# A change to a kernel

A Trainium2 kernel in Tile for eight cores. Each change is traced through the code before it is run; then its result is given, and at the end why.

## The inputs

From the reference program:

~~~python
D_MODEL = 1024
BATCH = 1
SEQ = 512
DEPTH = 2
N_MIXERS = 2
HEAD_DIM = 128
N_MAIN_HEADS = 12
N_MEM_HEADS = 4
N_MEM = 256
INNER = (N_MAIN_HEADS + N_MEM_HEADS) * HEAD_DIM
MAIN_W = N_MAIN_HEADS * HEAD_DIM
MEM_W = N_MEM_HEADS * HEAD_DIM
RET_KEY_DIM = HEAD_DIM // 2
BLOCK_Q = 128
RET_CHUNK = 128
ROPE_BASE = 10000.0
EPS = 1e-6
NEG = -1e30
FOX_IN = 3 * MAIN_W + N_MAIN_HEADS + MEM_W + INNER
RET_IN = 2 * N_MAIN_HEADS * RET_KEY_DIM + MAIN_W + MEM_W + INNER
N_FOX = len(range(0, DEPTH, N_MIXERS))
N_RET = len(range(1, DEPTH, N_MIXERS))
kernel_name = "fox_retention_interleaved_hybrid"
_drawn_inputs = setup_float32
def setup_float32(seed: int = 0) -> dict:
    key = jax.random.key(0)
    ks = jax.random.split(key, 10)
    f32 = jnp.float32
    x = jax.random.normal(ks[0], (BATCH, SEQ, D_MODEL), f32)
    mem = jax.random.normal(ks[1], (BATCH, N_MEM, D_MODEL), f32)
    norm_g = 1.0 + 0.02 * jax.random.normal(ks[2], (DEPTH, D_MODEL), f32)
    fox_w_in = jax.random.normal(ks[3], (N_FOX, D_MODEL, FOX_IN), f32) * D_MODEL ** -0.5
    fox_b_f = 3.0 + 0.5 * jax.random.normal(ks[4], (N_FOX, N_MAIN_HEADS), f32)
    ret_w_in = jax.random.normal(ks[5], (N_RET, D_MODEL, RET_IN), f32) * D_MODEL ** -0.5
    mem_norm_g = 1.0 + 0.02 * jax.random.normal(ks[6], (D_MODEL,), f32)
    w_mem_kv = jax.random.normal(ks[7], (DEPTH, D_MODEL, 2 * MEM_W), f32) * D_MODEL ** -0.5
    w_out = jax.random.normal(ks[8], (DEPTH, INNER, D_MODEL), f32) * INNER ** -0.5
    final_norm_g = 1.0 + 0.02 * jax.random.normal(ks[9], (D_MODEL,), f32)
    return {"x": x, "mem": mem, "norm_g": norm_g, "fox_w_in": fox_w_in, "fox_b_f": fox_b_f,
            "ret_w_in": ret_w_in, "mem_norm_g": mem_norm_g, "w_mem_kv": w_mem_kv,
            "w_out": w_out, "final_norm_g": final_norm_g}
def setup_float32(seed=0):
    import zlib
    import numpy as np
    out = dict(_drawn_inputs(seed))
    spreads = {}
    factors = {'norm_g': 2.703, 'mem_norm_g': 8.0, 'final_norm_g': 2.846}
    for name, (base, spread) in spreads.items():
        noise = np.random.default_rng([zlib.crc32(name.encode()), seed]).standard_normal(out[name].shape)
        drawn = base * np.exp(spread * noise) if base else spread * noise
        out[name] = __import__('jax').numpy.asarray(drawn.astype(out[name].dtype))
    for name, factor in factors.items():
        out[name] = (out[name] * factor).astype(out[name].dtype)
    return out
def setup_inputs():
    return {k: jnp.asarray(v).astype(jnp.bfloat16) for k, v in setup_float32(0).items()}
~~~

## The kernel

This version passes the check below.

~~~python
import numpy as np
import concourse.bass as bass
from concourse import mybir
from concourse.kernels.custom_comms.subchip_allgather import logical_to_physical_core_id
from concourse.libnrt import PhysicalAddress, get_dma_mask_from_physical
F = mybir.ActivationFunctionType
A = mybir.AluOpType
X = mybir.AxisListType.X
BF = mybir.dt.bfloat16
HF = mybir.dt.float16
F32 = mybir.dt.float32
ALL = [list(range(8))]
NH = 12
EPS = 1e-6
NEG = -1e30
CS = 64.0
def input_shard_spec():
    return {}
def _ret_tables():
    half = 32
    pos = np.arange(512, dtype=np.float64)
    inv = 1.0 / (10000.0 ** (np.arange(half) / half))
    ang = inv[:, None] * pos[None, :]
    cos = np.concatenate([np.cos(ang), np.cos(ang)], 0)
    sin = np.concatenate([-np.sin(ang), np.sin(ang)], 0)
    tabs = np.zeros((NH, 64, 4, 512), np.float32)
    for h in range(NH):
        lg = np.log1p(-np.exp2(-5.0 - h))
        gq = np.exp(lg * (pos - 256.0))
        gk = np.exp(-lg * (pos - 256.0)) * 64.0 ** -0.5
        tabs[h, :, 0] = cos * gq
        tabs[h, :, 1] = sin * gq
        tabs[h, :, 2] = cos * gk
        tabs[h, :, 3] = sin * gk
    return tabs
def _sel_tables():
    sel = np.zeros((8, NH, 2, 128), np.float32)
    for pid in range(8):
        g, par = pid // 2, pid % 2
        sel[pid, 3 * g + 2 * par, 0] = CS
        sel[pid, 3 * g + 1, 1] = CS
    return sel
def _mask_tables():
    tab = np.zeros((2, 128, 1280), np.float32)
    r = np.arange(128)
    for p in range(2):
        rows = (p * 128 + r, (3 - p) * 128 + r)
        tab[p, :, 0:256] = np.where(np.arange(256)[None, :] <= rows[0][:, None], 0.0, NEG)
        tab[p, :, 256:512] = np.where(np.arange(256, 512)[None, :] <= rows[1][:, None], 0.0, NEG)
        for i, (jb, j) in enumerate(((0, 0), (0, 1), (1, 0), (1, 1), (2, 1), (3, 1))):
            tab[p, :, 512 + i * 128 : 640 + i * 128] = (jb * 128 + r)[:, None] <= rows[j][None, :]
    return tab
def kernel(tc, ins, outs):
    import ml_dtypes
    nc = tc.nc
    out = outs[0]
    sel_d = nc.inline_tensor(_sel_tables().astype(np.float16), name="sel_tab")
    ret_d = nc.inline_tensor(_ret_tables().astype(ml_dtypes.bfloat16), name="ret_tab")
    mask_d = nc.inline_tensor(_mask_tables().astype(ml_dtypes.bfloat16), name="mask_tab")
    perm_np = np.zeros((128, 128), np.float32)
    for i in range(128):
        perm_np[i ^ 32, i] = 1.0
    perm_d = nc.inline_tensor(perm_np.astype(ml_dtypes.bfloat16), name="perm_tab")
    W1, W2, WKV, WO = ins["fox_w_in"], ins["ret_w_in"], ins["w_mem_kv"], ins["w_out"]
    with (
        tc.sbuf_pool(name="const", bufs=1) as cst,
        tc.sbuf_pool(name="work", bufs=1) as wk,
        tc.sbuf_pool(name="rot", bufs=3) as rot,
        tc.psum_pool(name="ps", bufs=2) as ps,
        tc.manual_schedule(engines={mybir.EngineType.PE, mybir.EngineType.Activation, mybir.EngineType.DVE}),
    ):
        LNEXP, SILU = "natural_log_exp_and_others", "silu_and_others"
        gst1 = cst.tile([16, 128], BF, name="gst1")
        nc.sync.dma_start(out=gst1[:], in_=ins["norm_g"].rearrange("l (a p) -> (l a) p", p=128))
        xT = wk.tile([128, 8, 512], BF, name="xT", tag="bigF")
        nc.scalar.preload_act_table_set(LNEXP)
        for a, b in ((0, 4), (4, 8)):
            nc.scalar.dma_start_transpose(out=xT[:, a:b, :], in_=ins["x"][0, :, 128 * a : 128 * b])
        wf = wk.tile([128, 8, NH], BF, name="wf")
        gst2 = cst.tile([16, 128], BF, name="gst2")
        nc.sync.dma_start(out=wf[:], in_=ins["fox_w_in"][0, :, 4608:4620].rearrange("(a p) c -> p a c", p=128))
        bfc = cst.tile([NH, 1], BF, name="bfc")
        with nc.allow_non_contiguous_dma(reason="tiny columns"):
            nc.sync.dma_start(out=bfc[:], in_=ins["fox_b_f"].rearrange("o h -> h o"))
        nc.sync.dma_start(out=gst2[0:8, :], in_=ins["mem_norm_g"].rearrange("(a p) -> a p", p=128))
        nc.sync.dma_start(out=gst2[8:16, :], in_=ins["final_norm_g"].rearrange("(a p) -> a p", p=128))
        pid = nc.sync.partition_id()
        grp, par = pid // 2, pid % 2
        hm = grp * 3 + par * 2
        hs = grp * 3 + 1
        ppid = nc.tensor.partition_id()
        ppar = ppid % 2
        psel = (ppid // 2 + 1) // 2 % 2
        slot = (ppar * 128, 128 - ppar * 128)
        qrow = (ppar * 128, 384 - ppar * 128)
        def wtile(name, cols, tag=None):
            return wk.tile([128, 8, cols], BF, name=name, tag=tag or name)
        def wload(dst, src, off, n):
            nc.sync.dma_start(out=dst, in_=src[:, bass.ds(off, n)].rearrange("(a p) c -> p a c", p=128))
        V1, K1, Q1, QM1, Z1 = 3072, 1536, 0, 4620, 5132
        wv1 = wtile("wv1", 256)
        wload(wv1[:], W1[0], (grp * 3 + par) * 128 + V1, 256)
        wk1 = wtile("wk1", 256, "w4a")
        wload(wk1[:], W1[0], (grp * 3 + par) * 128 + K1, 256)
        wq1 = wtile("wq1", 256, "w4b")
        wload(wq1[:], W1[0], (grp * 3 + par) * 128 + Q1, 256)
        mt = cst.tile([128, 1280], BF, name="mt")
        nc.sync.dma_start(out=mt[:], in_=mask_d[bass.ds(par, 1), :, :].rearrange("o p c -> (o p) c"))
        sel = cst.tile([NH, 2, 128], HF, name="sel")
        nc.sync.dma_start(out=sel[:], in_=sel_d[bass.ds(pid, 1), :, :, :].rearrange("o h a b -> (o h) a b"))
        mT = wk.tile([128, 8, 256], BF, name="mT")
        nc.sync.dma_start_transpose(out=mT[:], in_=ins["mem"][0])
        wqm1 = wtile("wqm1", 128)
        wload(wqm1[:], W1[0], grp * 128 + QM1, 128)
        wkm = [wtile(f"wkm{l}", 128) for l in range(2)]
        wvm = [wtile(f"wvm{l}", 128) for l in range(2)]
        wz1 = wtile("wz1", 256)
        wload(wz1[:], W1[0], (grp * 3 + par) * 128 + Z1, 256)
        wload(wkm[0][:], WKV[0], grp * 128, 128)
        wload(wvm[0][:], WKV[0], grp * 128 + 512, 128)
        wz1c = wtile("wz1c", 128)
        wload(wz1c[:], W1[0], grp * 128 + Z1 + 1536, 128)
        xres = wk.tile([64, 1024], BF, name="xres")
        nc.sync.dma_start(out=xres[:], in_=ins["x"][0, bass.ds(pid * 64, 64), :])
        wo = [wk.tile([128, 2, 8, 1024], BF, name="wo0", tag="wo"), None]
        def woload(l):
            mainv = WO[l, 0:1536, :].rearrange("(g h p) c -> p g h c", p=128, h=3)
            wv = wo[l][:, 0, :, :].rearrange("p (g q) c -> p g q c", q=2)
            for q in range(2):
                nc.sync.dma_start(out=wv[:, :, q, :], in_=mainv[:, :, 2 * q, :])
            if l == 1:
                nc.sync.dma_start(out=wo[l][:, 1, 4:8, :], in_=WO[l, 1536:2048, :].rearrange("(r p) c -> p r c", p=128))
                nc.sync.dma_start(out=wo[l][:, 1, 0:2, :], in_=mainv[:, 0:2, 1, :])
                return
            nc.sync.dma_start(out=wo[l][:, 1, 0:4, :], in_=mainv[:, :, 1, :])
            nc.sync.dma_start(out=wo[l][:, 1, 4:8, :], in_=WO[l, 1536:2048, :].rearrange("(r p) c -> p r c", p=128))
        woload(0)
        perm = cst.tile([128, 128], BF, name="perm")
        nc.sync.dma_start(out=perm[:], in_=perm_d[:, :])
        V2, K2, Q2, QM2, Z2 = 1536, 768, 0, 3072, 3584
        wq2 = wtile("wq2", 128)
        wk2 = wtile("wk2", 128)
        wload(wkm[1][:], WKV[1], grp * 128, 128)
        wz2 = wtile("wz2", 256)
        tabs = wk.tile([128, 4, 512], BF, name="tabs", tag="w4b")
        wz2c = wtile("wz2c", 128)
        wqm2 = wtile("wqm2", 128)
        wv2 = wtile("wv2", 256, "w4a")
        identf = cst.tile([128, 128], F32, name="identf")
        ident = cst.tile([128, 128], BF, name="ident")
        identh = cst.tile([128, 128], HF, name="identh")
        nmask = cst.tile([128, 128], BF, name="nmask")
        tri1 = cst.tile([128, 128], BF, name="tri1")
        ones_f = cst.tile([128, 128], F32, name="ones_f")
        ones_b = cst.tile([128, 512], BF, name="ones_b")
        epsc = cst.tile([128, 1], F32, name="epsc")
        nc.vector.memset(ones_b[:], 1.0)
        nc.vector.memset(epsc[:], EPS)
        onr = cst.tile([NH, 512], F32, name="onr")
        nc.gpsimd.memset(ones_f[:], 1.0)
        nc.gpsimd.affine_select(out=ident[:], in_=ones_f[:], pattern=[[-1, 128]], compare_op=A.is_equal, fill=0.0, base=0, channel_multiplier=1)
        nc.gpsimd.memset(nmask[:], 0.0)
        nc.gpsimd.affine_select(out=nmask[:], in_=nmask[:], pattern=[[-1, 128]], compare_op=A.is_ge, fill=NEG, base=0, channel_multiplier=1)
        nc.gpsimd.affine_select(out=identh[:], in_=ones_f[:], pattern=[[-1, 128]], compare_op=A.is_equal, fill=0.0, base=0, channel_multiplier=1)
        nc.gpsimd.memset(onr[:], 1.0)
        nc.gpsimd.affine_select(out=identf[:], in_=ones_f[:], pattern=[[-1, 128]], compare_op=A.is_equal, fill=0.0, base=0, channel_multiplier=1)
        nc.gpsimd.affine_select(out=tri1[:], in_=ones_f[:], pattern=[[1, 128]], compare_op=A.is_ge, fill=0.0, base=0, channel_multiplier=-1)
        def warm(n, tag="s"):
            wm = ps.tile([128, 512], F32, name="warm", tag=tag)
            for i in range(n):
                nc.tensor.matmul(wm[:], ones_b[:, 0:128], ones_b[:], start=(i == 0), stop=(i == n - 1))
        warm(4)
        gcol = cst.tile([128, 32], F32, name="gcol")
        def gtrans(i, g):
            gps = ps.tile([128, 16], BF, name="gps", tag="proj")
            nc.tensor.transpose(gps[:], g[:], ident[0:16, 0:16])
            nc.vector.tensor_copy(out=gcol[:, 16 * i : 16 * i + 16], in_=gps[:])
        gtrans(0, gst1)
        warm(6)
        bfu = cst.tile([NH, 1], F32, name="bfu")
        def inv_rms(dst, ssq, n):
            p0 = ssq.shape[0]
            tmp = rot.tile([128, 512], F32, name="lnt", tag="t")
            w = ssq.shape[-1]
            nc.scalar.activation(out=tmp[0:p0, 0:w], in_=ssq, func=F.Ln, scale=1.0 / n, bias=epsc[0:p0, :])
            nc.scalar.activation(out=dst, in_=tmp[0:p0, 0:w], func=F.Exp, scale=-0.5)
        def bcast_mm(hl, cols, name):
            dst = ps.tile([128, 512], F32, name=name, tag="s")
            for b, c in enumerate(cols):
                for i, t in enumerate(hl):
                    nc.tensor.matmul(dst[:, b * 128 : (b + 1) * 128], t[:, bass.ds(c, 1)].to_broadcast([128, 128]), identh[:], start=(b == 0 and i == 0), stop=(b == len(cols) - 1 and i == 1))
            return dst
        def hilo_cols(col, nb, name):
            hi = cst.tile([128, 4], HF, name=name + "h")
            lo = cst.tile([128, 4], HF, name=name + "l")
            nc.vector.tensor_copy(out=hi[:, 0:nb], in_=col)
            nc.vector.tensor_tensor(out=lo[:, 0:nb], in0=col, in1=hi[:, 0:nb], op=A.subtract)
            return hi, lo
        xg = wk.tile([128, 8, 512], HF, name="xg", tag="xg")
        xsq = wk.tile([128, 8, 512], BF, name="xsq", tag="bigA")
        ssx = ps.tile([128, 4], F32, name="ssx", tag="s")
        for k0, k1 in ((0, 4), (4, 8)):
            for k in range(k0, k1):
                nc.vector.tensor_scalar(out=xg[:, k, :], in0=xT[:, k, :], scalar1=gcol[:, k : k + 1], scalar2=None, op0=A.mult)
            for k in range(k0, k1):
                if k % 2 == 0:
                    nc.scalar.square(out=xsq[:, k, :], in_=xT[:, k, :])
                else:
                    nc.vector.tensor_tensor(out=xsq[:, k, :], in0=xT[:, k, :], in1=xT[:, k, :], op=A.mult)
            if k1 == 8:
                fp = ps.tile([128, 4, NH], F32, name="fp", tag="o")
                for b in range(4):
                    for k in range(8):
                        nc.tensor.matmul(fp[:, b, :], xg[:, k, b * 128 : (b + 1) * 128], wf[:, k, :], start=(b == 0 and k == 0), stop=(b == 3 and k == 7))
            for k in range(k0, k1):
                for b in range(4):
                    nc.tensor.matmul(ssx[:, b : b + 1], xsq[:, k, b * 128 : (b + 1) * 128], ones_b[:, 0:1], start=(k == 0 and b == 0), stop=(k == 7 and b == 3))
            if k1 < 8:
                warm(4, "proj")
        rstd1 = cst.tile([128, 4], F32, name="rstd1")
        inv_rms(rstd1[:], ssx[:], 1024.0)
        SC = 128.0 ** -0.5
        def proj_mm(wsl, rhs, n=512):
            p = ps.tile([128, 512], F32, name="pj", tag="proj")
            for k in range(8):
                nc.tensor.matmul(p[:, 0:n], wsl(k), rhs[:, k, 0:n], start=(k == 0), stop=(k == 7))
            return p
        rb1 = cst.tile([128, 512], F32, name="rb1", tag="rb1")
        def evac_scaled(dst, p, sc):
            nc.vector.scalar_tensor_tensor(out=dst, in0=p[:], scalar=sc, in1=rb1[:], op0=A.mult, op1=A.mult)
        v1 = wk.tile([128, 4, 256], HF, name="v1")
        fsb = wk.tile([128, 4, NH], F32, name="fsb")
        def v1_mm(b):
            p = ps.tile([128, 512], F32, name="pv", tag=("proj", "pt")[b % 2])
            for k in range(8):
                nc.tensor.matmul(p[:, 0:256], xg[:, k, b * 128 : (b + 1) * 128], wv1[:, k, :], start=(k == 0), stop=(k == 7))
            return p
        def v1_out(b, p):
            nc.scalar.activation(out=v1[:, b, :], in_=p[:, 0:256], func=F.Copy, scale=rstd1[:, b : b + 1])
        nc.vector.tensor_tensor(out=fsb[:], in0=fp[:], in1=rstd1[:].unsqueeze(2).to_broadcast([128, 4, NH]), op=A.mult)
        fab = wk.tile([NH, 512], F32, name="fab")
        fmn = wk.tile([NH, 512], F32, name="fmn")
        cneg = wk.tile([NH, 512], F32, name="cneg")
        p = v1_mm(0)
        v1_out(0, p)
        gtrans(1, gst2)
        nc.vector.tensor_copy(out=bfu[:], in_=bfc[:])
        fT = ps.tile([NH, 512], F32, name="fT", tag="o")
        for c in range(4):
            nc.tensor.matmul(fT[:, c * 128 : (c + 1) * 128], fsb[:, c, :], identf[:], is_transpose=True, start=(c == 0), stop=(c == 3))
        hl = hilo_cols(rstd1[:], 4, "rb")
        nc.scalar.activation(out=fab[:], in_=fT[:], func=F.Abs, bias=bfu[:])
        nc.scalar.activation(out=fab[:], in_=fab[:], func=F.Exp, scale=-1.0)
        nc.scalar.activation(out=fab[:], in_=fab[:], func=F.Ln, bias=1.0)
        nc.vector.tensor_scalar(out=fmn[:], in0=fT[:], scalar1=bfu[:], scalar2=0.0, op0=A.add, op1=A.min)
        p = v1_mm(1)
        rbp = bcast_mm(hl, range(4), "rbp")
        v1_out(1, p)
        nc.scalar.copy(out=rb1[:], in_=rbp[:])
        for b in range(2, 4):
            v1_out(b, v1_mm(b))
        kT1 = wk.tile([128, 2, 512], HF, name="kT1")
        qT1 = wk.tile([128, 512], HF, name="qT1")
        qs1 = wk.tile([128, 256], HF, name="qs1")
        rb1s = cst.tile([128, 256], F32, name="rb1s", tag="rb1s")
        rsp = bcast_mm(hl, (ppar, 3 - ppar), "rsp")
        nc.scalar.copy(out=rb1s[:], in_=rsp[:, 0:256])
        msq = wk.tile([128, 8, 256], BF, name="msq", tag="bigB")
        mg = wk.tile([128, 8, 256], HF, name="mg", tag="mg")
        for i in range(2):
            nc.scalar.square(out=msq[:, 4 * i : 4 * i + 4, :], in_=mT[:, 4 * i : 4 * i + 4, :])
        nc.vector.tensor_tensor(out=fab[:], in0=fab[:], in1=fmn[:], op=A.subtract)
        nc.vector.tensor_tensor_scan(out=cneg[:], data0=onr[:], data1=fab[:], initial=0.0, op0=A.mult, op1=A.add)
        chi = wk.tile([NH, 512], HF, name="chi")
        clo = wk.tile([NH, 512], HF, name="clo")
        nc.vector.tensor_scalar(out=chi[:], in0=cneg[:], scalar1=1.0 / CS, scalar2=None, op0=A.mult)
        nc.vector.scalar_tensor_tensor(out=clo[:], in0=cneg[:], scalar=1.0 / CS, in1=chi[:], op0=A.mult, op1=A.subtract)
        pk = proj_mm(lambda k: wk1[:, k, bass.ds(slot[0], 128)], xg)
        evac_scaled(kT1[:, 0, :], pk, 1.0)
        for k in range(8):
            nc.vector.tensor_scalar(out=mg[:, k, :], in0=mT[:, k, :], scalar1=gcol[:, 16 + k : 17 + k], scalar2=None, op0=A.mult)
        cb = wk.tile([128, 2, 512], F32, name="cb")
        for h in range(2):
            cp = ps.tile([128, 512], F32, name="cp", tag="pt")
            nc.tensor.matmul(cp[:], sel[:, h, :], chi[:], start=True, stop=False)
            nc.tensor.matmul(cp[:], sel[:, h, :], clo[:], start=False, stop=True)
            nc.scalar.copy(out=cb[:, h, :], in_=cp[:])
        pq = proj_mm(lambda k: wq1[:, k, bass.ds(slot[0], 128)], xg)
        evac_scaled(qT1[:], pq, SC)
        class Fox:
            ps = 0.5
            def __init__(self, h, ib, vget, o, first, last):
                self.h, self.ib, self.nkb, self.vget, self.o, self.first, self.last = h, ib, ib + 1, vget, o, first, last
            def score(self):
                h, ib = self.h, self.ib
                n = self.nkb * 128
                s = ps.tile([128, 512], F32, name="s", tag="s")
                if h == 0:
                    nc.tensor.matmul(s[:, 0:n], qT1[:, ib * 128 : n], kT1[:, 0, 0:n], start=True, stop=False)
                    nc.tensor.matmul(s[:, ib * 128 : n], ident[:], nmask[:], start=False, stop=True)
                else:
                    j = ib // 2
                    nc.tensor.matmul(s[:, 0:n], qs1[:, j * 128 : (j + 1) * 128], kT1[:, 1, 0:n], start=True, stop=False)
                    nc.tensor.matmul(s[:, n - 256 : n], ident[:], mt[:, j * 256 : (j + 1) * 256], start=False, stop=True)
                t = rot.tile([128, 512], F32, name="t", tag="t")
                self.negm = rot.tile([128, 1], F32, name="negm", tag="negm")
                nc.vector.tensor_tensor_reduce(out=t[:, 0:n], in0=s[:, 0:n], in1=cb[:, h, 0:n], scale=-1.0, scalar=3e38, op0=A.add, op1=A.min, accum_out=self.negm[:])
                self.t, self.sgn = t, -1.0
            def exp(self):
                n = self.nkb * 128
                self.p = rot.tile([128, 512], HF, name="p", tag="p")
                self.rs = rot.tile([128, 1], F32, name="rs", tag="rs")
                nc.scalar.activation(out=self.p[:, 0:n], in_=self.t[:, 0:n], func=F.Exp, bias=self.negm[:], scale=self.sgn, accum_out=self.rs[:])
            def norm(self):
                n = self.nkb * 128
                ri = rot.tile([128, 1], F32, name="ri", tag="ri")
                nc.vector.reciprocal(out=ri[:], in_=self.rs[:])
                nc.vector.tensor_scalar(out=self.p[:, 0:n], in0=self.p[:, 0:n], scalar1=ri[:], scalar2=self.ps, op0=A.mult, op1=A.mult)
            def trans(self):
                pt = ps.tile([128, 4, 128], HF, name="pt", tag="pt")
                for kb in range(self.nkb):
                    nc.tensor.transpose(pt[:, kb, :], self.p[:, kb * 128 : (kb + 1) * 128], identh[:])
                self.pts = rot.tile([128, 4, 128], HF, name="pts", tag="pts")
                nc.scalar.copy(out=self.pts[:, 0 : self.nkb, :], in_=pt[:, 0 : self.nkb, :])
            def pv(self):
                for kb in range(self.nkb):
                    nc.tensor.matmul(self.o, self.vget(kb), self.pts[:, kb, :], start=(self.first and kb == 0), stop=(self.last and kb == self.nkb - 1))
        class Mem(Fox):
            def __init__(self, qmT, l, ib, o, first, last):
                self.qmT, self.l, self.ib, self.nkb, self.o, self.first, self.last = qmT, l, ib, 2, o, first, last
                self.vget = lambda kb: vm[l][:, kb, :]
                self.ps = 0.5 if l == 0 else 1.0
            def score(self):
                s = ps.tile([128, 512], F32, name="sm", tag="s")
                nc.tensor.matmul(s[:, 0:256], self.qmT[:, self.ib * 128 : (self.ib + 1) * 128], km[self.l][:], start=True, stop=True)
                self.negm = rot.tile([128, 1], F32, name="negmm", tag="negm")
                nc.vector.tensor_reduce(out=self.negm[:], in_=s[:, 0:256], axis=X, op=A.max, negate=True)
                self.t, self.sgn = s, 1.0
        def exchange(dst, src, inv, pat, stream):
            with tc.collective(replica_groups=ALL, shared_outs=[dst], sems=1, stream=stream) as cc:
                inc = cc.remote_dma_broadcast_einops(dst, src, remote_sem=cc.sems[0], **{inv: pat})
                cc.wait_inc(cc.sems[0], inc, acquire=[dst])
        def a2a(l, t, src):
            r = wk.tile([128, 8, 64], HF, name=f"orcv{l}{t}")
            exchange(r[:], src[:], "rearrange", "R p (S r) -> S p R r", f"a{t}")
            return r
        rbm = cst.tile([128, 256], F32, name="rbm")
        rstdm = cst.tile([128, 2], F32, name="rstdm")
        km = [wk.tile([128, 256], HF, name=f"km{l}") for l in range(2)]
        vm = [wk.tile([128, 2, 128], HF, name=f"vm{l}") for l in range(2)]
        def mem_norm():
            ssm = ps.tile([128, 2], F32, name="ssm", tag="pt")
            for k in range(8):
                for b in range(2):
                    nc.tensor.matmul(ssm[:, b : b + 1], msq[:, k, b * 128 : (b + 1) * 128], ones_b[:, 0:1], start=(k == 0 and b == 0), stop=(k == 7 and b == 1))
            inv_rms(rstdm[:], ssm[:], 1024.0)
            nc.scalar.preload_act_table_set("exp_and_others")
        hlm = []
        def mem_col_a():
            hlm.extend(hilo_cols(rstdm[:], 2, "rbm"))
        def mem_col():
            rbmp = bcast_mm(hlm, range(2), "rbmp")
            nc.scalar.copy(out=rbm[:], in_=rbmp[:, 0:256])
        mk = {}
        def mem_k_mm(l):
            p = mk[l] = ps.tile([128, 512], F32, name="pkm", tag=("proj", "s")[l])
            for k in range(8):
                nc.tensor.matmul(p[:, 0:256], wkm[l][:, k, :], mg[:, k, :], start=(k == 0), stop=(k == 7))
        def mem_k_out(l):
            nc.vector.tensor_tensor(out=km[l][:], in0=mk[l][:, 0:256], in1=rbm[:], op=A.mult)
        def mem_k(l):
            mem_k_mm(l)
            mem_k_out(l)
        def mem_v(l, tag="proj"):
            p = ps.tile([128, 2, 128], F32, name="pvm", tag=tag)
            for b in range(2):
                for k in range(8):
                    nc.tensor.matmul(p[:, b, :], mg[:, k, b * 128 : (b + 1) * 128], wvm[l][:, k, :], start=(b == 0 and k == 0), stop=(b == 1 and k == 7))
            nc.vector.tensor_tensor(out=vm[l][:], in0=p[:], in1=rstdm[:].unsqueeze(2).to_broadcast([128, 2, 128]), op=A.mult)
        def halves(w, rhs):
            st = {}
            def lo():
                st["p"] = ps.tile([128, 512], F32, name="pj", tag="proj")
                for k in range(4):
                    nc.tensor.matmul(st["p"][:], w(k), rhs[:, k, :], start=(k == 0), stop=False)
            def hi():
                for k in range(4, 8):
                    nc.tensor.matmul(st["p"][:], w(k), rhs[:, k, :], start=False, stop=(k == 7))
            return lo, hi, st
        def sel_mm(p, c0, w, rhs, first, last):
            for k in range(8):
                for j in range(2):
                    nc.tensor.matmul(p[:, c0 + j * 128 : c0 + (j + 1) * 128], w(k), rhs(k, qrow[j]), start=(first and k == 0 and j == 0), stop=(last and k == 7 and j == 1))
        def xsel(k, r):
            return xg[:, k, bass.ds(r, 128)]
        qm1 = wk.tile([128, 256], HF, name="qm1")
        zo = wk.tile([128, 2, 512], HF, name="zo", tag="zo")
        zt_ = {}
        def gate_act(i, p, rb, n):
            z = rot.tile([128, 512], HF, name="z", tag="z")
            for c in range(0, 512, n):
                nc.vector.tensor_tensor(out=z[:, c : c + n], in0=p[:, c : c + n], in1=rb[:], op=A.mult)
            t = rot.tile([128, 512], HF, name="zt", tag="zt")
            nc.scalar.activation(out=t[:], in_=z[:], func=F.Tanh, scale=0.5)
            zt_[i] = z, t
        om = ps.tile([128, 512], F32, name="om", tag="o")
        ox = ps.tile([128, 512], F32, name="ox", tag="o")
        osnd = [wk.tile([128, 512], HF, name=f"osnd{t}", tag=f"osnd{t}") for t in range(3)]
        rcv0 = [None, None, None]
        omem = {}
        def zo_mul(t):
            src, c, n = ((om, 0, 512), (ox, 0, 256), (omem.get("t"), 256, 256))[t]
            i = min(t, 1)
            nc.vector.tensor_tensor(out=zo[:, i, c : c + n], in0=src[:, 0:n], in1=zt_[i][0][:, c : c + n], op=A.mult)
        def send0(t):
            i = min(t, 1)
            tt = zt_[i][1]
            if t == 0:
                nc.vector.scalar_tensor_tensor(out=osnd[0][:], in0=tt[:], scalar=1.0, in1=zo[:, 0, :], op0=A.add, op1=A.mult)
            else:
                c = (t - 1) * 256
                for x in range(2):
                    nc.vector.scalar_tensor_tensor(
                        out=osnd[t][:].rearrange("p (j x r) -> p j x r", j=2, x=2)[:, :, x, :],
                        in0=tt[:, c : c + 256].rearrange("p (j r) -> p j r", j=2),
                        scalar=1.0,
                        in1=zo[:, 1, c : c + 256].rearrange("p (j r) -> p j r", j=2),
                        op0=A.add,
                        op1=A.mult,
                    )
            rcv0[t] = a2a(0, t, osnd[t])
        blocks = [Fox(0, ib, lambda kb: v1[:, kb, bass.ds(slot[0], 128)], om[:, ib * 128 : (ib + 1) * 128], ib == 0, ib == 3) for ib in range(4)]
        blocks += [Fox(1, 2 * j + 1, lambda kb: v1[:, kb, bass.ds(slot[1], 128)], ox[:, j * 128 : (j + 1) * 128], j == 0, j == 1) for j in range(2)]
        blocks += [Mem(qm1, 0, j, None, j == 0, j == 1) for j in range(2)]
        class out_proj:
            def __init__(self, l, rcv, residual, tag):
                self.l, self.rcv, self.residual, self.tag, self.px = l, rcv, residual, tag, [None, None]
            def begin(self, i):
                p = self.px[i] = ps.tile([128, 4, 64], F32, name=f"px{self.l}{i}", tag=self.tag)
                self.residual(i, p)
            def main(self, i, cs=range(4)):
                p = self.px[i]
                for c in cs:
                    for R in range(8):
                        nc.tensor.matmul(p[:, c, :], wo[self.l][:, 0, R, (4 * i + c) * 128 : (4 * i + c + 1) * 128], self.rcv[0][:, R, :], start=False, stop=False)
            def part(self, i, t, last):
                p = self.px[i]
                for c in range(4):
                    for g in range(4):
                        nc.tensor.matmul(p[:, c, :], wo[self.l][:, 1, 4 * t + g, (4 * i + c) * 128 : (4 * i + c + 1) * 128], self.rcv[1 + t][:, bass.ds(psel + 2 * g, 1), :].rearrange("p a r -> p (a r)"), start=False, stop=(last and c == 3 and g == 3))
        x1 = wk.tile([128, 8, 64], HF, name="x1")
        x1g = [wk.tile([128, 4, 64], HF, name=f"x1g{i}") for i in range(2)]
        sq1 = wk.tile([128, 8, 64], BF, name="sq1")
        h2 = [wk.tile([128, 4, 8, 64], HF, name=f"h2{i}", tag=("bigB", "bigA")[i]) for i in range(2)]
        def res0(i, p):
            for c in range(4):
                nc.tensor.matmul(p[:, c, :], xres[:, (4 * i + c) * 128 : (4 * i + c + 1) * 128], ident[0:64, 0:64], start=(c == 0), stop=False)
        def done0(i, p):
            cs = slice(4 * i, 4 * i + 4)
            nc.vector.tensor_tensor(out=x1g[i][:], in0=p[:], in1=gcol[:, 8 + 4 * i : 12 + 4 * i].unsqueeze(2).to_broadcast([128, 4, 64]), op=A.mult)
            exchange(h2[i][:], x1g[i][:], "repeat", "R p k r -> S p k R r", f"h{i}")
            nc.scalar.square(out=sq1[:, cs, :], in_=p[:])
        px0 = out_proj(0, rcv0, res0, "proj")
        ks_lo, ks_hi, ks = halves(lambda k: wk1[:, k, bass.ds(slot[1], 128)], xg)
        zm_lo, zm_hi, zm = halves(lambda k: wz1[:, k, bass.ds(slot[0], 128)], xg)
        sp_ = {}
        def sel_proj(key, w, c0=0, first=True, last=True):
            def f():
                if first:
                    sp_[key] = ps.tile([128, 512], F32, name="psel", tag="proj")
                sel_mm(sp_[key], c0, w, xsel, first, last)
            return f
        def evac_sel(key, dst):
            return lambda: nc.vector.scalar_tensor_tensor(out=dst[:], in0=sp_[key][:, 0:256], scalar=SC, in1=rb1s[:], op0=A.mult, op1=A.mult)
        def gate(dst, src):
            nc.gpsimd.tensor_copy(out=dst, in_=src)
        def load_piece(w, off, src, c, h):
            gate(w[0:1, 0, c : c + 1], src[0:1, 0:1])
            wload(w[:, :, c : c + 64], W2[0], h * 64 + off, 64)
        def load_wvm():
            gate(wvm[1][0:1, 0, 0:1], zo[0:1, 0, 0:1])
            wload(wvm[1][:], WKV[1], grp * 128 + 512, 128)
        def load_vm():
            load_piece(wk2, K2, osnd[0], 0, hs)
        pre0 = {
            5: [lambda: zo_mul(0), load_wvm, lambda: send0(0), load_vm],
            6: [lambda: gate_act(1, sp_["z"], rb1s, 256)],
        }
        pre = {
            0: [evac_sel("q", qs1), mem_col_a],
            1: [evac_sel("m", qm1)],
            4: [lambda: gate_act(0, zm["p"], rb1, 512)],
            7: [lambda: px0.main(0, range(2)), lambda: zo_mul(1), lambda: send0(1), lambda: load_piece(wk2, K2, osnd[1], 64, hm)],
        }
        fill = {
            -2: [mem_norm, ks_hi],
            -1: [lambda: evac_scaled(kT1[:, 1, :], ks["p"], 1.0), sel_proj("q", lambda k: wq1[:, k, bass.ds(slot[1], 128)])],
            0: [sel_proj("m", lambda k: wqm1[:, k, :])],
            1: [mem_col, lambda: mem_k(0)],
            2: [lambda: mem_v(0)],
            3: [zm_lo, zm_hi],
            4: [sel_proj("z", lambda k: wz1[:, k, bass.ds(slot[1], 128)], 0, True, False)],
            5: [sel_proj("z", lambda k: wz1c[:, k, :], 256, False, True)],
            6: [lambda: warm(2), lambda: px0.begin(0), lambda: px0.begin(1)],
        }
        nb = len(blocks)
        ks_lo()
        for i in range(-2, nb + 1):
            for f in pre0.get(i, ()):
                f()
            if 0 <= i + 1 < nb:
                blocks[i + 1].norm()
            if i + 2 < nb:
                blocks[i + 2].score()
            if 0 <= i < nb:
                blocks[i].trans()
            for f in pre.get(i, ()):
                f()
            if i + 2 < nb:
                blocks[i + 2].exp()
            if i == 7:
                omem["t"] = ps.tile([128, 512], F32, name="omem", tag="o")
                for j in range(2):
                    blocks[6 + j].o = omem["t"][:, j * 128 : (j + 1) * 128]
            if i >= 1:
                blocks[i - 1].pv()
            for f in fill.get(i, ()):
                f()
        nc.scalar.preload_act_table_set(LNEXP)
        zo_mul(2)
        send0(2)
        load_piece(wq2, Q2, osnd[2], 0, hs)
        load_piece(wq2, Q2, osnd[2], 64, hm)
        gate(wqm2[0:1, 0, 0:1], osnd[2][0:1, 0:1])
        nc.sync.dma_start(out=wqm2[:, 0:4, :], in_=W2[0][0:512, bass.ds(grp * 128 + QM2, 128)].rearrange("(a p) c -> p a c", p=128))
        px0.main(0, range(2, 4))
        px0.main(1)
        px0.part(0, 0, False)
        px0.part(1, 0, False)
        for i in range(2):
            px0.part(i, 1, True)
            done0(i, px0.px[i])
        px = px0.px
        ss1 = ps.tile([128, 64], F32, name="ss1", tag="s")
        for c in range(8):
            if c == 4:
                mem_v(1, "pt")
            nc.tensor.matmul(ss1[:], ones_b[:, 0:128], sq1[:, c, :], start=(c == 0), stop=(c == 7))
        mem_k_mm(1)
        rb2 = cst.tile([128, 64], HF, name="rb2")
        inv_rms(rb2[:], ss1[:], 1024.0)
        gate(wqm2[0:1, 4, 0:1], sq1[0:1, 7, 0:1])
        nc.sync.dma_start(out=wqm2[:, 4:8, :], in_=W2[0][512:1024, bass.ds(grp * 128 + QM2, 128)].rearrange("(a p) c -> p a c", p=128))
        rbr = wk.tile([128, 8, 64], HF, name="rbr")
        exchange(rbr[:], rb2[:], "repeat", "R p r -> S p R r", "r")
        for i in range(2):
            nc.scalar.copy(out=x1[:, 4 * i : 4 * i + 4, :], in_=px[i][:])
        nc.scalar.preload_act_table_set(SILU)
        wo[1] = wk.tile([128, 2, 8, 1024], BF, name="wo1", tag="wo")
        hg = rb2[0:1, 0:1]
        for p0, h in ((0, hs), (64, hm)):
            gate(tabs[p0 : p0 + 1, 0, 0:1], rb2[p0 : p0 + 1, 0:1])
            nc.sync.dma_start(out=tabs[p0 : p0 + 64, :, :], in_=ret_d[bass.ds(h, 1), :, :, :].rearrange("o p a b -> (o p) a b"))
        gate(wz2[0:1, 0, 0:1], hg)
        wload(wz2[:], W2[0], (grp * 3 + par) * 128 + Z2, 256)
        gate(wz2c[0:1, 0, 0:1], hg)
        wload(wz2c[:], W2[0], grp * 128 + Z2 + 1536, 128)
        gate(wv2[0:1, 0, 0:1], hg)
        wload(wv2[:], W2[0], (grp * 3 + par) * 128 + V2, 256)
        gate(wo[1][0:1, 0:2, 0:8, 0:1], rb2[0:1, 0:16].rearrange("p (a b c) -> p a b c", a=2, c=1))
        woload(1)
        NP = 4
        PW = 1024 // NP
        fr = [wk.tile([64, 8, PW], BF, name=f"fr{i}", tag=("bigF", "xg", "mg", "wz1")[i]) for i in range(NP)]
        for f in fr:
            nc.gpsimd.memset(f[:].rearrange("p a b -> p (a b)").bitcast(F32), 0.0)
        def hk(k):
            return h2[k // 4][:, k % 4, :, :].rearrange("p a b -> p (a b)")
        rbf = rbr[:].rearrange("p a b -> p (a b)")
        rbk = cst.tile([128, 512], F32, name="rbk", tag="rb1")
        rb2s = cst.tile([128, 256], F32, name="rb2s", tag="rb1s")
        def proj2(p, w, ks, off=0):
            for k in ks:
                nc.tensor.matmul(p[:], w[:, k, bass.ds(off, 128)], hk(k), start=(k == 0), stop=(k == 7))
        v2 = wk.tile([128, 4, 256], BF, name="v2")
        qr = wk.tile([128, 512], BF, name="qr")
        kr = wk.tile([128, 512], BF, name="kr")
        qm2 = wk.tile([128, 256], HF, name="qm2")
        gt2 = wk.tile([128, 2, 512], HF, name="gt2")
        def rot_a(p, rb, ti):
            raw = rot.tile([128, 512], BF, name="raw", tag="z")
            nc.vector.tensor_tensor(out=raw[:], in0=p[:], in1=rb, op=A.mult)
            a = rot.tile([128, 512], BF, name="ra", tag="zt")
            nc.vector.tensor_tensor(out=a[:], in0=raw[:], in1=tabs[:, ti, :], op=A.mult)
            return raw, a
        def rot_b(ra, dst, ti):
            raw, a = ra
            sw = ps.tile([128, 512], F32, name="sw", tag="s")
            nc.tensor.matmul(sw[:], perm[:], raw[:], start=True, stop=True)
            b_ = rot.tile([128, 512], BF, name="rbb", tag="sqx")
            nc.vector.tensor_tensor(out=b_[:], in0=sw[:], in1=tabs[:, ti + 1, :], op=A.mult)
            nc.vector.tensor_tensor(out=dst[:], in0=a[:], in1=b_[:], op=A.add)
        def hsel(k, r):
            return hk(k)[:, bass.ds(r, 128)]
        def gate2(dst, p, rb):
            n = rb.shape[-1]
            z = rot.tile([128, 512], HF, name="z2", tag="p")
            nc.vector.tensor_tensor(out=z[:, 0:n], in0=p[:, 0:n], in1=rb, op=A.mult)
            nc.scalar.activation(out=dst, in_=z[:, 0:n], func=F.Silu)
        pkq = [ps.tile([128, 512], F32, name=f"pkq{i}", tag="proj") for i in range(2)]
        proj2(pkq[0], wk2, range(4))
        proj2(pkq[1], wq2, range(4))
        proj2(pkq[0], wk2, range(4, 8))
        rbs = ps.tile([128, 256], F32, name="rbs", tag="s")
        for j in range(2):
            nc.tensor.matmul(rbs[:, j * 128 : (j + 1) * 128], identh[:], rbf[:, bass.ds(qrow[j], 128)], start=(j == 0), stop=(j == 1))
        mem_k_out(1)
        nc.vector.tensor_tensor(out=rbk[:], in0=rbf, in1=rbf, op=A.mult)
        rk = rot_a(pkq[0], rbk[:], 2)
        proj2(pkq[1], wq2, range(4, 8))
        rq = rot_a(pkq[1], rbf, 0)
        nc.scalar.copy(out=rb2s[:], in_=rbs[:])
        p = ps.tile([128, 512], F32, name="pqm", tag="proj")
        sel_mm(p, 0, lambda k: wqm2[:, k, :], hsel, True, True)
        nc.vector.scalar_tensor_tensor(out=qm2[:], in0=p[:, 0:256], scalar=SC, in1=rb2s[:], op0=A.mult, op1=A.mult)
        rot_b(rk, kr, 2)
        rot_b(rq, qr, 0)
        pz = ps.tile([128, 512], F32, name="pz", tag="proj")
        proj2(pz, wz2, range(8), slot[0])
        gate2(gt2[:, 0, :], pz, rbf)
        p = ps.tile([128, 512], F32, name="pzm", tag="proj")
        sel_mm(p, 0, lambda k: wz2c[:, k, :], hsel, True, True)
        gate2(gt2[:, 1, 0:256], p, rb2s[:])
        nc.scalar.preload_act_table_set(LNEXP)
        zs = wk.tile([128, 2, 256], HF, name="zs", tag="zo")
        def v2_block(b):
            p = ps.tile([128, 512], F32, name="pv2", tag="proj")
            for k in range(8):
                nc.tensor.matmul(p[:, 0:256], hk(k)[:, b * 128 : (b + 1) * 128], wv2[:, k, :], start=(k == 0), stop=(k == 7))
            if b == 0:
                nc.vector.tensor_copy(out=v2[:, b, :], in_=p[:, 0:256])
            else:
                nc.scalar.copy(out=v2[:, b, :], in_=p[:, 0:256])
        osnd2 = [wk.tile([128, 512], HF, name=f"osndb{t}", tag=f"osnd{t}") for t in range(3)]
        o2 = [ps.tile([128, 512], F32, name=f"o2{h}", tag="o") for h in range(2)]
        prt = {}
        def ret_s(jb):
            c0 = jb * 128
            s = ps.tile([128, 512], F32, name="s2", tag="pt")
            nc.tensor.matmul(s[:, c0:512], kr[64:128, c0 : c0 + 128], qr[64:128, c0:512], start=True, stop=True)
            pr = rot.tile([128, 512], BF, name="pr", tag=f"pr{jb}", bufs=1)
            nc.vector.tensor_tensor(out=pr[:, c0 : c0 + 128], in0=s[:, c0 : c0 + 128], in1=tri1[:], op=A.mult)
            if jb < 3:
                nc.vector.tensor_copy(out=pr[:, c0 + 128 : 512], in_=s[:, c0 + 128 : 512])
            prt[jb] = pr
        def ret_pv(jb):
            c0 = jb * 128
            nc.tensor.matmul(o2[0][:, c0:512], v2[:, jb, bass.ds(slot[0], 128)], prt[jb][:, c0:512], start=(jb == 0), stop=(jb == 3))
        def ret_ss(half):
            blks = ((0, 0), (0, 1), (1, 0), (1, 1)) if half == 0 else ((2, 1), (3, 1))
            n = 128 * len(blks)
            s = ps.tile([128, 512], F32, name="s3", tag="pt")
            for i, (jb, j) in enumerate(blks):
                nc.tensor.matmul(s[:, i * 128 : (i + 1) * 128], kr[0:64, jb * 128 : (jb + 1) * 128], qr[0:64, bass.ds(qrow[j], 128)], start=(i == 0), stop=(i == len(blks) - 1))
            pr = rot.tile([128, 512], BF, name="prs", tag=f"prs{half}", bufs=1)
            nc.vector.tensor_tensor(out=pr[:, 0:n], in0=s[:, 0:n], in1=mt[:, 512 + 512 * half : 512 + 512 * half + n], op=A.mult)
            prt["s", half] = pr
        def ret_spv():
            for jb in range(4):
                rhs = prt["s", jb // 2][:, 256 * jb : 256 * jb + 256] if jb < 2 else prt["s", 1][:, (jb - 2) * 128 : (jb - 1) * 128]
                nc.tensor.matmul(o2[1][:, (0 if jb < 2 else 128) : 256], v2[:, jb, bass.ds(slot[1], 128)], rhs, start=(jb == 0), stop=(jb == 3))
        sqt, ogt = {}, {}
        RN = (512, 256)
        def ret_sq(h):
            sqt[h] = rot.tile([128, 512], BF, name="sq2", tag="sqx")
            nc.scalar.square(out=sqt[h][:, 0 : RN[h]], in_=o2[h][:, 0 : RN[h]])
        def ret_gate(h):
            ogt[h] = rot.tile([128, 512], BF, name="og", tag="z")
            nc.vector.tensor_tensor(out=ogt[h][:, 0 : RN[h]], in0=o2[h][:, 0 : RN[h]], in1=(gt2[:, 0, :], zs[:, 0, :])[h], op=A.mult)
        def dup(t):
            return [osnd2[t][:].rearrange("p (j x r) -> p j x r", j=2, x=2)[:, :, x, :] for x in range(2)]
        def two(ap):
            return ap.rearrange("p (j r) -> p j r", j=2)
        fbt = {}
        def ret_ms(h):
            n = RN[h]
            sp = ps.tile([128, 512], F32, name="sp2", tag="s")
            nc.tensor.matmul(sp[:, 0:n], ones_b[:, 0:128], sqt[h][:, 0:n], start=True, stop=True)
            fbt[h] = rot.tile([128, 512], BF, name="fb", tag="zt")
            inv_rms(fbt[h][:, 0:n], sp[:, 0:n], 128.0)
        def ret_out():
            nc.vector.tensor_tensor(out=osnd2[0][:], in0=ogt[0][:], in1=fbt[0][:], op=A.mult)
        def sh_z():
            p = ps.tile([128, 512], F32, name="pzs", tag="proj")
            sel_mm(p, 0, lambda k: wz2[:, k, bass.ds(slot[1], 128)], hsel, True, True)
            nc.vector.tensor_tensor(out=zs[:, 0, :], in0=p[:, 0:256], in1=rb2s[:], op=A.mult)
        def sh_clamp():
            nc.vector.tensor_scalar(out=zs[:, 1, :], in0=zs[:, 0, :], scalar1=-80.0, scalar2=None, op0=A.max)
        e_ = rot.tile([128, 512], F32, name="ez", tag="t")
        def sh_exp():
            nc.scalar.activation(out=e_[:, 0:256], in_=zs[:, 1, :], func=F.Exp, scale=-1.0)
            nc.scalar.activation(out=e_[:, 0:256], in_=e_[:, 0:256], func=F.Ln, bias=1.0)
        def sh_out():
            sp = ps.tile([128, 512], F32, name="sp3", tag="s")
            nc.tensor.matmul(sp[:, 0:256], ones_b[:, 0:128], sqt[1][:, 0:256], start=True, stop=True)
            u = rot.tile([128, 512], F32, name="lnu", tag="t")
            nc.scalar.activation(out=u[:, 0:256], in_=sp[:, 0:256], func=F.Ln, scale=1.0 / 128.0, bias=epsc[:])
            nc.vector.scalar_tensor_tensor(out=u[:, 0:256], in0=e_[:, 0:256], scalar=2.0, in1=u[:, 0:256], op0=A.mult, op1=A.add)
            w = rot.tile([128, 512], BF, name="wsh", tag="zt")
            nc.scalar.activation(out=w[:, 0:256], in_=u[:, 0:256], func=F.Exp, scale=-0.5)
            for d in dup(1):
                nc.vector.tensor_tensor(out=d, in0=two(ogt[1][:, 0:256]), in1=two(w[:, 0:256]), op=A.mult)
        oxm = [None]
        mb = [Mem(qm2, 1, j, None, j == 0, j == 1) for j in range(2)]
        def mem_pv(j):
            if j == 0:
                oxm[0] = ps.tile([128, 512], F32, name="oxm", tag="proj")
            mb[j].o = oxm[0][:, j * 128 : (j + 1) * 128]
            mb[j].pv()
        def mem_score(i):
            mb[i].score()
            mb[i].exp()
        v2_block(0)
        mem_score(0)
        ret_s(0)
        v2_block(1)
        mem_score(1)
        ret_s(1)
        mb[0].norm()
        v2_block(2)
        ret_s(2)
        mb[1].norm()
        mb[0].trans()
        v2_block(3)
        mb[1].trans()
        ret_s(3)
        mem_pv(0)
        ret_pv(0)
        ret_pv(1)
        mem_pv(1)
        ret_pv(2)
        ret_pv(3)
        mo = wk.tile([128, 256], HF, name="mo")
        ret_sq(0)
        nc.scalar.copy(out=mo[:], in_=oxm[0][:, 0:256])
        ret_ss(0)
        ret_ss(1)
        for d in dup(2):
            nc.gpsimd.tensor_tensor(out=d, in0=two(mo[:]), in1=two(gt2[:, 1, 0:256]), op=A.mult)
        ob2 = a2a(1, 2, osnd2[2])
        ret_gate(0)
        ret_ms(0)
        gate(wo[1][0:1, 1, 2:4, 0:1], fbt[0][0:1, 0:2].rearrange("p (a b) -> p a b", b=1))
        nc.sync.dma_start(out=wo[1][:, 1, 2:4, :], in_=WO[1, 0:1536, :].rearrange("(g h p) c -> p g h c", p=128, h=3)[:, 2:4, 1, :])
        sh_z()
        sh_clamp()
        ret_out()
        ob0 = a2a(1, 0, osnd2[0])
        ret_spv()
        ret_sq(1)
        ret_gate(1)
        sh_exp()
        sh_out()
        ob1 = a2a(1, 1, osnd2[1])
        x2g = wk.tile([128, 8, 64], BF, name="x2g")
        sq3 = wk.tile([128, 8, 64], BF, name="sq3")
        ss3 = ps.tile([64, 1], F32, name="ss3", tag="s")
        tps = [ps.tile([64, 4, 128], BF, name=f"tps{i}", tag="proj") for i in range(2)]
        def res1(i, p):
            nc.tensor.matmul(p[:], identh[:], x1[:, 4 * i : 4 * i + 4, :], start=True, stop=False)
        def done1(i, p):
            cs = slice(4 * i, 4 * i + 4)
            nc.scalar.square(out=sq3[:, cs, :], in_=p[:])
            nc.vector.tensor_tensor(out=x2g[:, cs, :], in0=p[:], in1=gcol[:, 24 + 4 * i : 28 + 4 * i].unsqueeze(2).to_broadcast([128, 4, 64]), op=A.mult)
            if i == 1:
                for c in range(8):
                    nc.tensor.matmul(ss3[:], sq3[:, c, :], ones_b[:, 0:1], start=(c == 0), stop=(c == 7))
                for c in range(8):
                    nc.tensor.transpose(tps[c // 4][:, c % 4, :], x2g[:, c, :], ident[:])
        px1 = out_proj(1, (ob0, ob1, ob2), res1, "pt")
        px1.begin(0)
        px1.begin(1)
        px1.part(0, 1, False)
        px1.part(1, 1, False)
        px1.main(0)
        px1.main(1)
        for i in range(2):
            px1.part(i, 0, True)
            done1(i, px1.px[i])
        rf = cst.tile([64, 1], F32, name="rf")
        inv_rms(rf[:], ss3[:], 1024.0)
        fin = [wk.tile([64, PW], BF, name=f"fin{i}") for i in range(NP)]
        tpf = [t[:].rearrange("p a b -> p (a b)") for t in tps]
        for i in range(NP):
            src = tpf[i // 2][:, (i % 2) * PW : (i % 2 + 1) * PW]
            if i == 2:
                nc.scalar.activation(out=fin[i][:], in_=src, func=F.Copy, scale=rf[:])
            else:
                nc.vector.tensor_scalar(out=fin[i][:], in0=src, scalar1=rf[:], scalar2=None, op0=A.mult)
        with tc.collective(replica_groups=ALL, shared_outs=[f[:] for f in fr], sems=NP, stream="h") as cc:
            for arm in tc.SwitchCoreId([mybir.EngineType.Pool]):
                rank = arm.logical % 8
                chip = [logical_to_physical_core_id(arm.logical - rank + r, arm.node_id_4, trn_type="TRN2") for r in range(8)]
                masks = [get_dma_mask_from_physical(c, chip[0]) for c in chip]
                to = PhysicalAddress.from_phys(chip[0])
                for i in range(NP):
                    cc.remote_dma(fr[i][:, rank, :], fin[i][:], remote_sem=cc.sems[i], pid=to.pnc, routing_id=to.rid, dma_engine_mask=masks[rank])
                if rank == 0:
                    for i in range(NP):
                        cc.wait_inc(cc.sems[i], sum(bin(m).count("1") for m in masks), acquire=[fr[i][:]])
        outv = out[0].rearrange("(R r) c -> r R c", r=64)
        for i in range(NP):
            (nc.sync, nc.scalar)[i % 2].dma_start(out=outv[:, :, i * PW : (i + 1) * PW], in_=fr[i][:])
~~~

## The check

Each version is built for the chip and then run in the instruction-level simulator with its race detector on. The run must end, and the outputs must be finite and agree with the reference within bounds. A version can fail by a data race, a semaphore race, a deadlock, NaN or inf, wrong values, a read of memory that it has not written, or a refusal by the build. The simulator fills memory that was never written with NaN and refuses most reads of bytes that still belong to an earlier tile. Tile gives a tile its slot at its first write; tiles of one tag take their slots in the order in which the code first writes them, while other ready work may be reordered; a deadlock over slots is found when the kernel is built.

## Change 1, to the kernel above

~~~diff
--- before.py
+++ after.py
@@ -156,6 +156,8 @@
         epsc = cst.tile([128, 1], F32, name="epsc")
         nc.vector.memset(ones_b[:], 1.0)
         nc.vector.memset(epsc[:], EPS)
+        mean_d = cst.tile([128, 1], BF, name="mean_d")
+        nc.vector.memset(mean_d[:], 1.0 / 1024.0)
         onr = cst.tile([NH, 512], F32, name="onr")
         nc.gpsimd.memset(ones_f[:], 1.0)
         nc.gpsimd.affine_select(out=ident[:], in_=ones_f[:], pattern=[[-1, 128]], compare_op=A.is_equal, fill=0.0, base=0, channel_multiplier=1)
@@ -774,7 +776,7 @@
             nc.vector.tensor_tensor(out=x2g[:, cs, :], in0=p[:], in1=gcol[:, 24 + 4 * i : 28 + 4 * i].unsqueeze(2).to_broadcast([128, 4, 64]), op=A.mult)
             if i == 1:
                 for c in range(8):
-                    nc.tensor.matmul(ss3[:], sq3[:, c, :], ones_b[:, 0:1], start=(c == 0), stop=(c == 7))
+                    nc.tensor.matmul(ss3[:], sq3[:, c, :], mean_d[:], start=(c == 0), stop=(c == 7))
                 for c in range(8):
                     nc.tensor.transpose(tps[c // 4][:, c % 4, :], x2g[:, c, :], ident[:])
         px1 = out_proj(1, (ob0, ob1, ob2), res1, "pt")
@@ -788,7 +790,7 @@
             px1.part(i, 0, True)
             done1(i, px1.px[i])
         rf = cst.tile([64, 1], F32, name="rf")
-        inv_rms(rf[:], ss3[:], 1024.0)
+        nc.gpsimd.tensor_scalar(out=rf[:], in0=ss3[:], scalar1=EPS, scalar2=-0.5, op0=A.add, op1=A.pow)
         fin = [wk.tile([64, PW], BF, name=f"fin{i}") for i in range(NP)]
         tpf = [t[:].rearrange("p a b -> p (a b)") for t in tps]
         for i in range(NP):
~~~

### Trace

1. The diff, hunk by hunk.
 - Hunk 1 adds `mean_d`, a [128, 1] BF tile in pool `cst` (bufs=1, own tag by name), and a VectorE memset of it to 1/1024.
 - Hunk 2 swaps the moving operand of the eight `ss3` matmuls from `ones_b[:, 0:1]` to `mean_d[:]`. `ss3` is a [64, 1] F32 PSUM tile, tag "s".
 - Hunk 3 removes `inv_rms(rf[:], ss3[:], 1024.0)`, which was two ScalarE activations through a `rot` tile with tag "t". It puts in one `nc.gpsimd.tensor_scalar` with out `rf[:]`, in0 `ss3[:]`, scalars EPS and -0.5, ops add and pow.

2. `mean_d`: who writes it before the first read? `nc.vector.memset(mean_d[:], 1.0 / 1024.0)` stands near the start, and the only reads are in `done1(1, ...)` at the tail. The tile has its own name in a bufs=1 pool and is never reallocated, so no slot waits on another tile. 1/1024 is 2^-10, a power of two, exact in bf16. Growth is one small column tile, so no space sum is called for. The write closes the question.

3. The `ss3` matmuls: `nc.tensor.matmul(ss3[:], sq3[:, c, :], mean_d[:], start=(c == 0), stop=(c == 7))`. The stationary operand is [128, 64] bf16 and the moving operand [128, 1] bf16, so the output is [64, 1], as declared. At c=0 start is true and the bits of the bank are cleared; at c=3 the product adds; at c=7 stop is true. All eight write one column with no other group in the tile. The result is the mean of squares, in place of the sum. Shapes and dtypes match the former `ones_b[:, 0:1]`; this closes.

4. Arithmetic of the new `rf`: does the scaling agree with the old one? The old path computed exp(-0.5 * ln(ss/1024 + eps)), with `scale=1.0 / n` and `bias=epsc`. The new one computes (mean + EPS)^(-0.5), with mean already divided by 1024. These are the same function, so the values would be right if the instruction could run.

5. Operands of the new instruction, one at a time.
 - Out: `rf = cst.tile([64, 1], F32, name="rf")`, in pool `cst`, which is an `sbuf_pool`. GpSimd may write SBUF.
 - In0: `ss3 = ps.tile([64, 1], F32, name="ss3", tag="s")`, and `ps` is `tc.psum_pool(name="ps", bufs=2)`. So in0 is in PSUM.
 - Engine: `nc.gpsimd`, named outright, so no automatic engine choice can move it to VectorE or ScalarE.
 May GpSimd read PSUM? The Trainium skill's page "PSUM — Partial Sum Buffer" gives GpSimdE neither a read nor a write of PSUM, and says any GpSimd instruction with a PSUM operand fails the compiler back end's verifier. Its GPSIMD page agrees that the engine has no PSUM access. No copy of `ss3` to SBUF stands between the last matmul and this line. The suspicion is followed to a failure: the operand is not allowed for the engine.

6. Does any other GpSimd line in the kernel read PSUM, which would suggest a path that has been missed? `gate` runs `nc.gpsimd.tensor_copy(out=dst, in_=src)`, with sources `osnd[0]`, `zo`, `sq1`, `rb2` and `fbt[0]`, all from `wk`, `cst` or `rot`, that is SBUF. The `mo * gt2` product reads `mo` and `gt2`, both from `wk`; for it `nc.scalar.copy(out=mo[:], in_=oxm[0][:, 0:256])` first takes the PSUM data to SBUF. The memsets and `affine_select` calls touch `cst` or `fr` tiles. So every other GpSimd operand is in SBUF, and the new line is the only exception.

7. Remaining places, briefly. Removing `inv_rms` takes away two ScalarE activations and one allocation of tag "t" in `rot`; nothing later in the code allocates that tag, so no later tile loses a release. The readers of `rf`, namely the `fin` loop's `scale=rf[:]` on ScalarE and `scalar1=rf[:]` on VectorE, see the same tile with a writer that precedes them in the code. GpSimd is not among the `manual_schedule` engines, yet the write of `rf` remains a tracked tile access. The Trainium skill does not say whether `pow` is offered on GpSimd; the verdict does not need it.

8. Weighing. The constant, the matmuls and the formula hold. The one fault is the PSUM operand of `nc.gpsimd.tensor_scalar`, which is met on every schedule and before any value is computed. The forecast is that the version does not pass: the build refuses it for an operand that its engine cannot reach.

Verdict before the run: the build refuses it (chance of passing: 3 in 100).

### Result

The version was refused by the build.

~~~text
AssertionError: tensor_scalar on nc.gpsimd: op0=add and op1=pow must each be one of bypass, add, subtract, mult, max, min, is_equal, is_gt, is_ge, is_le, is_lt, the Pool engine's TENSOR_SCALAR op set (neuron-cc: NCC_IXCG966 "Instruction engine check failed (Pool)"; a bit-vector op pair is a Vector-engine-only form there, NCC_IBIR766). not_equal and the bit-vector ops run on nc.vector.tensor_scalar; divide, pow, mod and abs_max on neither engine's tensor_scalar
~~~

## Why change 1 failed

Another version passed the same check. Against the failing version:

~~~diff
--- before.py
+++ after.py
@@ -156,8 +156,6 @@
         epsc = cst.tile([128, 1], F32, name="epsc")
         nc.vector.memset(ones_b[:], 1.0)
         nc.vector.memset(epsc[:], EPS)
-        mean_d = cst.tile([128, 1], BF, name="mean_d")
-        nc.vector.memset(mean_d[:], 1.0 / 1024.0)
         onr = cst.tile([NH, 512], F32, name="onr")
         nc.gpsimd.memset(ones_f[:], 1.0)
         nc.gpsimd.affine_select(out=ident[:], in_=ones_f[:], pattern=[[-1, 128]], compare_op=A.is_equal, fill=0.0, base=0, channel_multiplier=1)
@@ -776,9 +774,10 @@
             nc.vector.tensor_tensor(out=x2g[:, cs, :], in0=p[:], in1=gcol[:, 24 + 4 * i : 28 + 4 * i].unsqueeze(2).to_broadcast([128, 4, 64]), op=A.mult)
             if i == 1:
                 for c in range(8):
-                    nc.tensor.matmul(ss3[:], sq3[:, c, :], mean_d[:], start=(c == 0), stop=(c == 7))
+                    nc.tensor.matmul(ss3[:], sq3[:, c, :], ones_b[:, 0:1], start=(c == 0), stop=(c == 7))
                 for c in range(8):
                     nc.tensor.transpose(tps[c // 4][:, c % 4, :], x2g[:, c, :], ident[:])
+        nc.scalar.preload_act_table_set("abs_reciprocal_sqrt_and_small")
         px1 = out_proj(1, (ob0, ob1, ob2), res1, "pt")
         px1.begin(0)
         px1.begin(1)
@@ -790,7 +789,7 @@
             px1.part(i, 0, True)
             done1(i, px1.px[i])
         rf = cst.tile([64, 1], F32, name="rf")
-        nc.gpsimd.tensor_scalar(out=rf[:], in0=ss3[:], scalar1=EPS, scalar2=-0.5, op0=A.add, op1=A.pow)
+        nc.scalar.activation(out=rf[:], in_=ss3[:], func=F.Abs_reciprocal_sqrt, scale=1.0 / 1024.0, bias=epsc[0:64, :])
         fin = [wk.tile([64, PW], BF, name=f"fin{i}") for i in range(NP)]
         tpf = [t[:].rearrange("p a b -> p (a b)") for t in tps]
         for i in range(NP):
~~~

The build stops at `nc.gpsimd.tensor_scalar(out=rf[:], in0=ss3[:], scalar1=EPS, scalar2=-0.5, op0=A.add, op1=A.pow)`. The message gives the deciding rule: on `nc.gpsimd`, both ops of a tensor_scalar must come from a printed list. `add` is on that list and `pow` is not, so the op pair is refused. The message adds that `pow` runs on "neither engine's tensor_scalar", so moving the same line to VectorE would not help.

The same line has a second fault that this message does not name. `ss3` comes from `ps.tile([64, 1], F32, name="ss3", tag="s")`, a PSUM pool, and the Trainium skill's PSUM page says GpSimd cannot access PSUM and that such an operand fails the back end's verifier. Which check would have spoken next is not run.

The passing version replaces the line with a ScalarE `F.Abs_reciprocal_sqrt` activation, using `scale=1.0 / 1024.0` and `bias=epsc[0:64, :]`. That removes both causes: no `pow` in a tensor_scalar, and a PSUM read by an engine that the PSUM page allows. It is a cure, not a silenced check. The `ss3` matmuls return to `ones_b[:, 0:1]` because the division by 1024 is again in the scale.

On a chip. The build refuses this version, so no program exists and nothing reaches a chip.

The trace in hindsight. The build refused the line that the trace named, but for a cause the trace left open: the message objects to `op1=pow`, while step 5 decided on the PSUM operand. That operand is a real second fault by the Trainium skill's PSUM page, and the passing version no longer has it. Step 7 set the true cause aside: the skill "does not say whether `pow` is offered on GpSimd; the verdict does not need it"; the message settles that it is not offered in GpSimd's tensor_scalar. Step 8 is false in "The one fault is the PSUM operand": the line has two, and `pow` was reported first. Step 6's list of `gate` sources is incomplete: it leaves out `osnd[1]` and `osnd[2]`, which the `load_piece` calls for `wk2` and `wq2` also pass; both are `wk` tiles, so its conclusion stands. Step 4's algebra holds, but no run tests it.

To carry over. When an instruction is moved to GpSimd, check each ALU op against the set that engine's form accepts as well as the memory of each operand; here `pow` was refused in tensor_scalar and `ss3` lay in PSUM.
